# A change to a kernel

A Trainium2 kernel in Tile for eight cores. Each change is traced through the code before it is run; then its result is given, and at the end why.

## The inputs

From the reference program:

~~~python
D_MODEL = 1024
BATCH = 1
SEQ = 512
DEPTH = 2
CHUNK = 64
Q_BLOCK = 128
HEAD_DIM = 64
FOX_HEADS = 4
SB_HEADS = 4
SWA_HEADS = 8
SWA_KV_HEADS = 1
SWA_GROUP = SWA_HEADS // SWA_KV_HEADS
SWA_WINDOW = 128
WINDOW_CHUNKS = SWA_WINDOW // CHUNK
D_MIX = (FOX_HEADS + SB_HEADS + SWA_HEADS) * HEAD_DIM
FOX_W = FOX_HEADS * HEAD_DIM
SB_W = SB_HEADS * HEAD_DIM
SWA_W = SWA_HEADS * HEAD_DIM
SWA_KV_W = SWA_KV_HEADS * HEAD_DIM
IN_SPLITS = (FOX_W, FOX_W, FOX_W, FOX_HEADS, SB_W, SB_W, SB_W, SWA_W, SWA_KV_W, SWA_KV_W)
IN_COLS = sum(IN_SPLITS)
D_FF = 4 * D_MODEL
NUM_BUCKETS = 32
MAX_DISTANCE = 128
EPS = 1e-6
kernel_name = "hymba_style_fox_stickbreak_swa_sink_block"
_drawn_inputs = setup_float32
def setup_float32(seed: int = 0) -> dict:
    key = jax.random.key(0)
    ks = jax.random.split(key, 16)
    f32 = jnp.float32
    def gain(k, shape):
        return 1.0 + 0.02 * jax.random.normal(k, shape, f32)
    return {
        "x": jax.random.normal(ks[0], (BATCH, SEQ, D_MODEL), f32),
        "attn_norm_g": gain(ks[1], (DEPTH, D_MODEL)),
        "w_in": jax.random.normal(ks[2], (DEPTH, D_MODEL, IN_COLS), f32) * D_MODEL ** -0.5,
        "b_forget": jax.random.uniform(ks[3], (DEPTH, FOX_HEADS), f32, minval=1.0, maxval=4.0),
        "fox_q_norm_g": gain(ks[4], (DEPTH, HEAD_DIM)),
        "fox_k_norm_g": gain(ks[5], (DEPTH, HEAD_DIM)),
        "swa_q_norm_g": gain(ks[6], (DEPTH, HEAD_DIM)),
        "swa_k_norm_g": gain(ks[7], (DEPTH, HEAD_DIM)),
        "swa_sinks": 0.5 * jax.random.normal(ks[8], (DEPTH, SWA_HEADS), f32),
        "rel_bias": 0.5 * jax.random.normal(ks[9], (NUM_BUCKETS, SWA_HEADS), f32),
        "group_norm_g": gain(ks[10], (DEPTH, D_MIX)),
        "w_out": jax.random.normal(ks[11], (DEPTH, D_MIX, D_MODEL), f32) * D_MIX ** -0.5,
        "mlp_norm_g": gain(ks[12], (DEPTH, D_MODEL)),
        "w_up": jax.random.normal(ks[13], (DEPTH, D_MODEL, D_FF), f32) * D_MODEL ** -0.5,
        "w_down": jax.random.normal(ks[14], (DEPTH, D_FF, D_MODEL), f32) * D_FF ** -0.5,
    }
def setup_float32(seed=0):
    import zlib
    import numpy as np
    out = dict(_drawn_inputs(seed))
    spreads = {}
    factors = {'fox_q_norm_g': 8.0,
     'fox_k_norm_g': 7.959,
     'swa_q_norm_g': 5.359,
     'swa_k_norm_g': 5.168,
     'swa_sinks': 64.0,
     'group_norm_g': 3.053,
     'mlp_norm_g': 2.999}
    for name, (base, spread) in spreads.items():
        noise = np.random.default_rng([zlib.crc32(name.encode()), seed]).standard_normal(out[name].shape)
        drawn = base * np.exp(spread * noise) if base else spread * noise
        out[name] = jnp.asarray(drawn.astype(out[name].dtype))
    for name, factor in factors.items():
        out[name] = (out[name] * factor).astype(out[name].dtype)
    return out
def setup_inputs():
    return {k: jnp.asarray(v).astype(jnp.bfloat16) for k, v in setup_float32(0).items()}
~~~

## The kernel

This version passes the check below. Parts that the changes do not touch are left out, as marked.

~~~python
import math
import numpy as np
import ml_dtypes
import concourse.bass as bass
from concourse import mybir
AF = mybir.ActivationFunctionType
ALU = mybir.AluOpType
AX = mybir.AxisListType
BF = mybir.dt.bfloat16
HF = mybir.dt.float16
F32 = mybir.dt.float32
GROUPS = [list(range(8))]
NEG = -1e30
EPS = 1e-6
L = 2
def input_shard_spec():
    ax = ("core_a", "core_b", "hbm")
    return {"x": (None, ax, None), "w_up": (None, None, ax), "w_down": (None, ax, None)}
def _bucket(rel):
    half, max_exact = 16, 8
    side = np.where(rel > 0, half, 0)
    n = np.abs(rel)
    n_large = np.maximum(n, max_exact).astype(np.float32)
    large = max_exact + (
        np.log(n_large / np.float32(max_exact)).astype(np.float32)
        / np.float32(math.log(128 / max_exact))
        * np.float32(half - max_exact)
    ).astype(np.int32)
    large = np.minimum(large, half - 1)
    return side + np.where(n < max_exact, n, large)
# ... lines 31 to 62 left out
def kernel(tc, ins, outs):
# ... lines 64 to 71 left out
    tab_d = nc.dram_tensor("tab", [8, 192], BF, kind="Internal")
    def bc(ap, shape):
        return ap.to_broadcast(shape)
    with (
# ... lines 76 to 79 left out
    ):
        nc.scalar.preload_act_table_set("natural_log_exp_and_others")
        def ps(name, dt=F32):
            n = 512 if dt == F32 else 1024
            return pp.tile([128, n], dt, tag="b", name=name)
        def big8(name, shape):
            t = bigp.tile([128, 4096], HF, tag="big8", name=name)
            a = t[0:shape[0], :]
            if len(shape) == 3:
                return a.rearrange("p (a b) -> p a b", a=shape[1])
            return a.rearrange("p (a b c) -> p a b c", a=shape[1], b=shape[2])
        mm = nc.tensor.matmul
        act = nc.scalar.activation
        tt = nc.vector.tensor_tensor
        stt = nc.vector.scalar_tensor_tensor
        cb = sb.tile([128, big.shape[1]], BF, name="cb")
        cfm = sb.tile([128, 2], F32, name="cfm")
        oneh = sb.tile([32, 192], BF, name="oneh_s")
        xo = sb.tile([64, 1024], BF, name="xo")
        rel = sb.tile([32, 8], BF, name="rel")
        G = sb.tile([16, 128], BF, name="grow")
        G1 = sb.tile([32, 128], BF, name="grow1")
        G2 = sb.tile([4, 128], BF, name="grow2")
        sk = sb.tile([128, 2, 2], BF, name="sk")
        W = [sb.tile([128, 8, 385], BF, name=f"w_in{l}") for l in range(L)]
        WO = [sb.tile([128, 8, 1024], BF, name=f"w_o{l}") for l in range(L)]
        WU = [sb.tile([128, 8, 512], BF, name=f"w_u{l}") for l in range(L)]
        WD = [sb.tile([128, 4, 1024], BF, name=f"w_d{l}") for l in range(L)]
        base = pid * 64 + is_sb * 516
        hd4 = pid % 4
        def load_w_in(l):
            src = ins["w_in"][l]
            r = []
            for dst, off, n in (
                (0, base, 64), (64, pid * 64 + 1540, 64), (128, base + 256, 64),
                (192, 2052, 128), (320, base + 512, 64), (384, hd4 + 768, 1),
            ):
                sl = src[:, bass.ds(off, n)] if not isinstance(off, int) else src[:, off:off + n]
                r.append(nc.sync.dma_start(out=W[l][:, :, dst:dst + n], in_=sl.rearrange("(k p) c -> p k c", p=128)))
            return r
# ... lines 120 to 125 left out
        for i, nm in enumerate(("fox_q_norm_g", "fox_k_norm_g")):
            nc.sync.dma_start(out=G2[2 * i:2 + 2 * i, 0:64], in_=ins[nm][:, :])
        for i, nm in enumerate(("swa_q_norm_g", "swa_k_norm_g")):
# ... lines 129 to 137 left out
        def after(dmas, ins_):
            for d in dmas:
                tc.add_manual_dep(d.ins, ins_.ins.name, mybir.DependencyInfo(
                    mybir.DependencyClass.Sync, mybir.DependencyReason.DATA), reason="load order")
        def load_wo(l):
            return [nc.sync.dma_start(
                out=WO[l][64 * h:64 * h + 64, 4 * q:4 * q + 4, :],
                in_=ins["w_out"][l, 512 * h + 256 * q:512 * h + 256 * q + 256, :].rearrange("(r p) c -> p r c", p=64))
                for q in range(2) for h in range(2)]
        def load_mlp(l):
            r = []
            for q in range(2):
                r.append(nc.sync.dma_start(out=WU[l][:, 4 * q:4 * q + 4, :], in_=ins["w_up"][l, 512 * q:512 * q + 512, :].rearrange("(k p) f -> p k f", p=128)))
            for q in range(2):
                r.append(nc.sync.dma_start(out=WD[l][:, 2 * q:2 * q + 2, :], in_=ins["w_down"][l, 256 * q:256 * q + 256, :].rearrange("(k p) f -> p k f", p=128)))
            return r
        def cst(k):
            o, n = offs[k]
            return cb[:, o:o + n]
        anti, ones, cpre = cst("anti"), cst("ones"), cst("cpre")
        identity = sb.tile([128, 128], BF, name="identity")
        nc.gpsimd.memset(identity[:], 1.0)
        nc.gpsimd.affine_select(identity[:], identity[:], pattern=[[-1, 128]], compare_op=ALU.is_equal, fill=0.0, base=0, channel_multiplier=1)
        ident = identity[:]
        eps_t = sb.tile([128, 1], F32, name="eps_t")
        nc.vector.memset(eps_t[:], EPS)
        epsc = eps_t[:, 0:1]
        onef = sb.tile([1, 1], F32, name="onef")
        nc.vector.memset(onef[:], 1.0)
        def mean_sq(x, name):
            xsq = wk.tile([128, 8, 64], BF, name="xsq")
            act(xsq[:], x[:], AF.Square)
            pS = ps("pS")
            for c in range(8):
                mm(pS[:, 0:64], cst("mean"), xsq[:, c, :], start=(c == 0), stop=(c == 7), skip_group_check=True)
            mean_col(pS, xsq)
            return pS
        def mean_col(pS, xsq):
            for c in range(8):
                for h in range(2):
                    mm(pS[64 * h:64 * h + 64, 64:65], xsq[:, c, :], cst("mean")[:, 0:1], start=(c == 0), stop=(c == 7), skip_group_check=True)
        def row_scale(pS, name):
            ln = sb.tile([128, 64], F32, name="ln" + name)
            act(ln[:], pS[:, 0:64], AF.Ln, bias=epsc)
            al = sb.tile([128, 64], F32, name="al" + name)
            act(al[:], ln[:], AF.Exp, scale=-0.5)
            nc.vector.tensor_scalar(al[:], al[:], 1.0, None, ALU.min)
            return ln, al
        def row_col(pS, name):
            c = sb.tile([128, 1], F32, name="ac" + name)
            act(c[:], pS, AF.Ln, bias=epsc)
            act(c[:], c[:], AF.Exp, scale=-1.0)
            nc.vector.tensor_scalar(c[:], c[:], 1.0, None, ALU.min)
            return c
        def scaled_ms(pS, al2, name):
            so = sb.tile([128, 1], F32, name="so" + name)
            stt(so[:], pS, EPS, al2[:], ALU.add, ALU.mult)
            return so
        def send_rows(dst, x, c0, c1, gidx, al):
            for c in range(c0, c1):
                stt(dst[:, c, :], x[:, c, :], gcol[:, gidx + c:gidx + c + 1], al[:], ALU.mult, ALU.mult)
        xres = sb.tile([128, 8, 64], F32, name="xres")
        gcol = sb.tile([128, 48], F32, name="gcol")
        sqx = wk.tile([64, 1024], BF, name="sqx")
        ms0 = sb.tile([128, 1], F32, name="ms0")
        act(sqx[:], xo[:], AF.Square, scale=1.0 / 32, accum_out=ms0[0:64, :])
        act(ms0[64:128, :], ms0[0:64, :], AF.Copy)
        l0 = sb.tile([128, 1], F32, name="l0")
        act(l0[0:64, :], ms0[0:64, :], AF.Ln, bias=epsc[0:64, :])
        a0 = sb.tile([128, 1], F32, name="a0")
        act(a0[0:64, :], l0[0:64, :], AF.Exp, scale=-0.5)
        nc.vector.tensor_scalar(a0[0:64, :], a0[0:64, :], 1.0, None, ALU.min)
        xsc = sb.tile([64, 1024], HF, name="xsc")
# ... lines 211 to 218 left out
        sX = sb.tile([128, 8], F32, name="sX")
        xgX = sb.tile([128, 8, 64], HF, name="xgX")
# ... lines 221 to 231 left out
        pt = ps("pxo", BF)
# ... lines 233 to 236 left out
        dga = sb.tile([64, 64], F32, name="dga")
        nc.vector.tensor_scalar(dga[:], ident[0:64, 0:64], a0[0:64, 0:1], None, ALU.mult)
        onesf = sb.tile([64, 128], F32, name="onesf")
        nc.vector.memset(onesf[:], 1.0)
        mm(pa[:, 0:64], onesf[:], dga[:], start=True, stop=True)
        al = sb.tile([128, 64], F32, name="alx")
# ... lines 243 to 245 left out
        gA = sb.tile([128, 2], F32, name="gA")
        gB = sb.tile([128, 2], F32, name="gB")
        nc.vector.tensor_copy(gA[:], pg[:, 0:2])
        tt(gB[:], gA[:], pg[:, 2:4], ALU.mult)
        nc.vector.tensor_scalar(gA[:], gB[:], cfm[:, 0:1], cfm[:, 1:2], ALU.mult, ALU.add)
        nc.vector.tensor_scalar(gA[:], gA[:], 0.125, None, ALU.mult)
        skf = sb.tile([128, 2, 2], F32, name="skf")
        nc.vector.tensor_copy(skf[:], sk[:])
        RT = sb.tile([128, 4, 386], HF, name="RT")
        RW = RT[:, :, 0:384].rearrange("p j (g d) -> p j g d", g=6)
        VE = sb.tile([128, 4, 64], HF, name="VE")
        nc.gpsimd.memset(VE[:], 0.0)
        BR = sb.tile([128, 2, 128], BF, name="BR")
        pt = ps("ptab")
        mm(pt[0:8, 0:192], rel[:, :], oneh[:, :], start=True, stop=True)
        tab_s = sb.tile([8, 192], BF, name="tab_s")
        nc.vector.tensor_copy(tab_s[:], pt[0:8, 0:192])
        nc.sync.dma_start(out=tab_d[:, :], in_=tab_s[:])
        def toep_ap(start, np_, nf):
            a = tab_d[bass.ds(pid, 1), start:start + nf]
            return bass.AP(a.tensor, a.offset, [[1, np_], [1, nf]])
        nc.sync.dma_start(out=BR[0:64, 1, :], in_=toep_ap(0, 64, 128))
        nc.sync.dma_start(out=BR[64:128, 1, 0:64], in_=toep_ap(64, 64, 64))
# ... lines 269 to 271 left out
        late = load_wo(0) + load_mlp(0)
        pg = ps("pg3", BF)
        nc.tensor.transpose(pg[:, 0:32], G1[:, :], ident[0:32, 0:32])
        nc.vector.tensor_copy(gcol[:, 16:48], pg[:, 0:32])
        def warm(n):
            t = ps("warm")
            for _ in range(n):
                mm(t[:], cb[:, 0:128], cb[:, 0:512], start=True, stop=True, skip_group_check=True)
        def normed(l, pj, sgat, QT, KT, norm, gates, early):
            T = wk.tile([128, 4, 5], F32, name="T")
            sc = wk.tile([128, 4], F32, name="sc")
            rs = wk.tile([128, 4], F32, name="rs")
            for h in range(2):
                r = slice(64 * h, 64 * h + 64)
                nc.gpsimd.tensor_scalar(sc[r], sgat[r, h::2], EPS, None, ALU.mult)
                act(rs[r], sgat[r, h::2], AF.Ln)
            act(rs[:], rs[:], AF.Exp, scale=-0.5)
            sq = wk.tile([128, 4, 256], F32, name="sq")
            ng = len(norm)
            g0, gs = norm[0], norm[1] - norm[0]
            def squares(j):
                act(sq[:, j, :], pj[j][:, 0:256], AF.Square, scale=0.125)
                v = sq[:, j, :].rearrange("p (g d) -> p g d", g=4)
                nc.vector.tensor_reduce(T[:, j, g0::gs][:, 0:ng] if gs > 1 else T[:, j, 0:4], v[:, g0::gs] if gs > 1 else v, AX.X, ALU.add)
            def values(j):
                act(RT[:, j, 256:385], pj[j][:, 256:385], AF.Copy, scale=rs[:, j:j + 1])
            def scales(j0):
                t = T[:, j0:j0 + 2, 0:4]
                t = t if gs == 1 else t[:, :, g0::gs]
                tt(t, t, bc(sc[:, j0:j0 + 2].unsqueeze(2), [128, 2, ng]), ALU.add)
                act(t, t, AF.Ln)
                act(t, t, AF.Exp, scale=-0.5)
                if ng < 4:
                    nc.vector.tensor_copy(T[:, j0:j0 + 2, 0:4:2], bc(rs[:, j0:j0 + 2].unsqueeze(2), [128, 2, 2]))
            def turn(j):
                tt(RW[:, j, 0:4, :], pj[j][:, 0:256].rearrange("p (g d) -> p g d", g=4), bc(T[:, j, 0:4].unsqueeze(2), [128, 4, 64]), ALU.mult)
                pt = ps("pqk")
                for i in range(2):
                    mm(pt[:, 128 * i:128 * i + 128], RW[:, j, 2 * i:2 * i + 2, :], ident, start=True, stop=True, skip_group_check=True)
                r = slice(128 * j, 128 * j + 128)
                act(KT[:, r], pt[:, 128:256], AF.Copy)
                if j % 2:
                    act(QT[:, r], pt[:, 0:128], AF.Copy, scale=gA[:, l:l + 1])
                else:
                    nc.vector.tensor_scalar(QT[:, r], pt[:, 0:128], gA[:, l:l + 1], None, ALU.mult)
            warm(8)
            squares(0)
            values(0)
            squares(1)
            values(1)
            with tc.high_priority():
                scales(0)
            squares(2)
            squares(3)
            with tc.high_priority():
                scales(2)
            values(2)
            values(3)
            with tc.high_priority():
                gates()
            turn(0)
            turn(1)
            early()
            turn(2)
            turn(3)
            nc.gpsimd.tensor_copy(VE[0:64, :, :], RW[0:64, :, 4, :])
            nc.gpsimd.tensor_copy(VE[64:128, 1:4, :], RW[64:128, 0:3, 4, :])
        def swa_logits(QT, KT):
            zr = ps("zr")
            mm(zr[:, 0:128], anti, BR[:, 0, :], start=True, stop=False, skip_group_check=True)
            mm(zr[:, 128:512], anti, bc(BR[:, 1:2, :], [128, 3, 128]), start=False, stop=False, skip_group_check=True)
            for c in range(8):
                j, o = c // 2, c % 2
                q = QT[64:128, 64 * c:64 * c + 64]
                if o:
                    mm(zr[64:128, 128 * j:128 * j + 128], q, KT[64:128, 64 * c - 64:64 * c + 64], start=False, stop=True, skip_group_check=True)
                else:
                    mm(zr[0:64, 128 * j:128 * j + 64], q, KT[64:128, 64 * c:64 * c + 64], start=False, stop=True, skip_group_check=True)
                    if c:
                        mm(zr[0:64, 128 * j + 64:128 * j + 128], q, KT[64:128, 64 * c - 64:64 * c], start=False, stop=True, skip_group_check=True)
            return zr
        def swa_max(l, zr):
            mx = wk.tile([128, 4], F32, name="mx")
            nc.vector.tensor_reduce(mx[:], zr[:].rearrange("p (j k) -> p j k", j=4), AX.X, ALU.max)
            nm = wk.tile([128, 4], F32, name="nm")
            nc.vector.tensor_scalar(nm[:], mx[:], skf[:, 0, l:l + 1], -1.0, ALU.max, ALU.mult)
            return nm
        def swa_exp(l, zr, nm):
            es = wk.tile([128, 4], F32, name="es")
            act(es[:], nm[:], AF.Exp, bias=skf[:, 0, l:l + 1])
            P = wk.tile([128, 512], HF, name="Ps")
            sm = wk.tile([128, 4], F32, name="sms")
            for j in range(4):
                act(P[:, 128 * j:128 * j + 128], zr[:, 128 * j:128 * j + 128], AF.Exp, bias=nm[:, j:j + 1], accum_out=sm[:, j:j + 1])
            tt(sm[:], sm[:], es[:], ALU.add)
            nc.vector.reciprocal(sm[:], sm[:])
            return P, sm
        def swa_flip(P, rs):
            pt = ps("pts")
            for j in range(4):
                dg = wk.tile([128, 128], HF, name=f"dgs{j}")
                nc.vector.tensor_scalar(dg[:], ident, rs[:, j:j + 1], None, ALU.mult)
                mm(pt[:, 128 * j:128 * j + 128], P[:, 128 * j:128 * j + 128], dg[:], start=True, stop=True, skip_group_check=True)
            PT = wk.tile([128, 512], HF, name="PTs")
            act(PT[:, 0:256], pt[:, 0:256], AF.Copy)
            nc.vector.tensor_copy(PT[:, 256:512], pt[:, 256:512])
            return PT
        def swa_out(PT, po):
            for c in range(8):
                j = c // 2
                o = po[64:128, 64 * c:64 * c + 64]
                p = PT[:, 64 * c:64 * c + 64]
                mm(o, RW[:, j, 4, :] if c % 2 else VE[:, j, :], p, start=True, stop=True, skip_group_check=True)
        def send(po, msg):
            nc.vector.tensor_copy(msg[:, 256:512], po[:, 256:512])
            act(msg[:, 0:256], po[:, 0:256], AF.Copy)
        def fox(l, pj, sgat, QT, KT, msg):
            nch = wk.tile([128, 2, 4], BF, name="nch")
            def gates():
                f1 = wk.tile([128, 4], F32, name="f1")
                nc.vector.tensor_scalar(f1[:], RT[:, :, 384], skf[:, 1, l:l + 1], -1.0, ALU.add, ALU.mult)
                f2 = wk.tile([128, 4], F32, name="f2")
                nc.vector.tensor_scalar(f2[:], f1[:], 30.0, None, ALU.min)
                act(f2[:], f2[:], AF.Exp)
                act(f2[:], f2[:], AF.Ln, bias=1.0)
                nlf = wk.tile([128, 4], F32, name="nlf")
                tt(nlf[:], f1[:], f2[:], ALU.max)
                nh = wk.tile([128, 2, 4], BF, name="nh")
                nc.vector.tensor_copy(nh[:, 0, :], nlf[:])
                tt(nh[:, 1, :], nlf[:], nh[:, 0, :], ALU.subtract)
                pc = ps("pc")
                mm(pc[:, 0:4], cpre, nh[:, 0, :], start=True, stop=False, skip_group_check=True)
                mm(pc[:, 0:4], cpre, nh[:, 1, :], start=False, stop=False, skip_group_check=True)
                for i in range(3):
                    for h in range(2):
                        mm(pc[:, i + 1:4], ones, bc(nh[:, h, i:i + 1], [128, 3 - i]), start=False, stop=(i == 2 and h == 1), skip_group_check=True)
                nc.vector.tensor_copy(nch[:, 0, :], pc[:, 0:4])
                tt(nch[:, 1, :], pc[:, 0:4], nch[:, 0, :], ALU.subtract)
            nmf, smf = wk.tile([128, 4], F32, name="nmf"), wk.tile([128, 4], F32, name="smf")
            def logits(j):
                n = 128 * (j + 1)
                z = ps("zrow")
                mm(z[:, 128 * j:n], ident, cst("masku"), start=True, stop=False, skip_group_check=True)
                mm(z[:, 0:n], QT[0:64, 128 * j:n], KT[0:64, 0:n], start=False, stop=False, skip_group_check=True)
                for i in range(j + 1):
                    for h in range(2):
                        mm(z[:, 128 * i:128 * i + 128], bc(nch[:, h, i:i + 1], [128, 128]), ident, start=False, stop=(i == j and h == 1), skip_group_check=True)
                return z
            def top(j, z):
                nc.vector.tensor_reduce(nmf[:, j:j + 1], z[:, 0:128 * (j + 1)], AX.X, ALU.max, negate=True)
            def soft(j, z):
                n = 128 * (j + 1)
                P = wk.tile([128, 512], HF, name=f"Pf{j}")
                act(P[:, 0:n], z[:, 0:n], AF.Exp, bias=nmf[:, j:j + 1], accum_out=smf[:, j:j + 1])
                return P
            def diag(j):
                nc.vector.reciprocal(smf[:, j:j + 1], smf[:, j:j + 1])
                dg = wk.tile([128, 128], HF, name=f"dgf{j}")
                nc.vector.tensor_scalar(dg[:], ident, smf[:, j:j + 1], None, ALU.mult)
                return dg
            def flip(j, P, dg):
                n = 128 * (j + 1)
                pt = ps("ptf")
                for i in range(j + 1):
                    mm(pt[:, 128 * i:128 * i + 128], P[:, 128 * i:128 * i + 128], dg[:], start=True, stop=True, skip_group_check=True)
                PT = wk.tile([128, 512], HF, name=f"PT{j}")
                h = n // 2
                if j > 1:
                    act(PT[:, 0:h], pt[:, 0:h], AF.Copy)
                    nc.vector.tensor_copy(PT[:, h:n], pt[:, h:n])
                elif j:
                    nc.vector.tensor_copy(PT[:, 0:n], pt[:, 0:n])
                else:
                    act(PT[:, 0:n], pt[:, 0:n], AF.Copy)
                return PT
            def out_of(j, PT):
                for i in range(j + 1):
                    mm(po[0:64, 128 * j:128 * j + 128], RW[:, i, 5, :], PT[:, 128 * i:128 * i + 128], start=(i == 0), stop=(i == j), skip_group_check=True)
            zs = [None] * 4
            def early():
                zs[0] = logits(0)
                zs[1] = logits(1)
            normed(l, pj, sgat, QT, KT, (0, 1, 2, 3), gates, early)
            top(0, zs[0])
            top(1, zs[1])
            z3 = logits(3)
            zr = swa_logits(QT, KT)
            z2 = logits(2)
            P0 = soft(0, zs[0])
            P1 = soft(1, zs[1])
            d0 = diag(0)
            d1 = diag(1)
            f0 = flip(0, P0, d0)
            f1 = flip(1, P1, d1)
            top(3, z3)
            nm = swa_max(l, zr)
            P3 = soft(3, z3)
            top(2, z2)
            d3 = diag(3)
            f3 = flip(3, P3, d3)
            P2 = soft(2, z2)
            Ps, rs = swa_exp(l, zr, nm)
            d2 = diag(2)
            po = ps("po")
            out_of(0, f0)
            out_of(1, f1)
            f2 = flip(2, P2, d2)
            out_of(3, f3)
            fs = swa_flip(Ps, rs)
            out_of(2, f2)
            swa_out(fs, po)
            send(po, msg)
            warm(10)
        def stick(l, pj, sgat, QT, KT, msg):
            def logits(j):
                n = 128 * (j + 1)
                z = ps("zT")
                for i in range(j + 1):
                    mm(z[:, 128 * i:128 * i + 128], KT[0:64, 128 * i:128 * i + 128], QT[0:64, 128 * j:n], start=(i == 0), stop=False, skip_group_check=True)
                mm(z[:, 128 * j:n], ident, cst("masks"), start=False, stop=True, skip_group_check=True)
                return z
            def soft1(j, z):
                n = 128 * (j + 1)
                a = wk.tile([128, 512], F32, name=f"az{j % 2}")
                nc.vector.tensor_scalar(a[:, 0:n], z[:, 0:n], 30.0, None, ALU.min)
                act(a[:, 0:n], a[:, 0:n], AF.Exp)
                act(a[:, 0:n], a[:, 0:n], AF.Ln, bias=1.0)
                return a
            def soft2(j, z, a):
                n = 128 * (j + 1)
                lt = wk.tile([128, 512], HF, name=f"Pf{j}")
                stt(lt[:, 0:n], z[:, 0:n], 60000.0, a[:, 0:n], ALU.min, ALU.max)
                return lt
            def sums(j, z, ls):
                for i in range(j + 1):
                    lt = ls[:, 128 * i:128 * i + 128]
                    mm(z[:, 128 * i:128 * i + 128], cst("ntri"), lt, start=False, stop=(i == j), skip_group_check=True)
                    if i:
                        mm(z[:, 0:128 * i], cst("nones"), bc(lt.unsqueeze(1), [128, i, 128]), start=False, stop=(i == j), skip_group_check=True)
            def weights(j, z):
                n = 128 * (j + 1)
                p = wk.tile([128, 512], HF, name=f"PT{j}")
                act(p[:, 0:n], z[:, 0:n], AF.Exp)
                return p
            def out_of(j, p):
                for i in range(j + 1):
                    mm(po[0:64, 128 * j:128 * j + 128], RW[:, i, 5, :], p[:, 128 * i:128 * i + 128], start=(i == 0), stop=(i == j), skip_group_check=True)
            normed(l, pj, sgat, QT, KT, (1, 3), lambda: None, lambda: None)
            z3 = logits(3)
            z2 = logits(2)
            zr = swa_logits(QT, KT)
            z1 = logits(1)
            z0 = logits(0)
            a3 = soft1(3, z3)
            a2 = soft1(2, z2)
            nm = swa_max(l, zr)
            l3 = soft2(3, z3, a3)
            sums(3, z3, l3)
            l2 = soft2(2, z2, a2)
            Ps, rs = swa_exp(l, zr, nm)
            sums(2, z2, l2)
            w3 = weights(3, z3)
            a1 = soft1(1, z1)
            a0 = soft1(0, z0)
            fs = swa_flip(Ps, rs)
            po = ps("po")
            out_of(3, w3)
            w2 = weights(2, z2)
            l1 = soft2(1, z1, a1)
            l0 = soft2(0, z0, a0)
            sums(1, z1, l1)
            sums(0, z0, l0)
            swa_out(fs, po)
            out_of(2, w2)
            w1 = weights(1, z1)
            w0 = weights(0, z0)
            out_of(1, w1)
            out_of(0, w0)
            send(po, msg)
            warm(10)
        hT = hX.rearrange("p c r f -> p c (r f)")
        xcur = xres
        sgat = sX
        for l in range(L):
            pj = [ps(f"pj{j}") for j in range(4)]
            for ks in ((0, 1), (2, 3), (4, 5), (6, 7)):
                for j in range(4):
                    for k in ks:
                        mm(pj[j][:, 0:385], hT[:, k, 128 * j:128 * j + 128], W[l][:, k, :], start=(k == 0), stop=(k == 7))
            if l == 0:
                late += load_w_in(1)
            else:
                late = load_wo(1) + load_mlp(1)
                after(late, last_d)
            QT = sb.tile([128, 512], HF, name=f"QT{l}")
            KT = sb.tile([128, 512], HF, name=f"KT{l}")
            msg = sb.tile([128, 512], HF, name=f"msg{l}")
            with tc.If(pid < 4) as cmp:
                fox(l, pj, sgat, QT, KT, msg)
            with cmp.Else():
                stick(l, pj, sgat, QT, KT, msg)
            oR = sb.tile([128, 8, 64], HF, name=f"oR{l}")
            with tc.collective(replica_groups=GROUPS, shared_outs=[oR[:]], sems=1) as cc:
                inc = cc.remote_dma_broadcast_einops(
                    oR[:], msg[:].rearrange("p (s f) -> p s f", s=8), remote_sem=cc.sems[0], rearrange="R p S f -> S p R f")
                cc.wait_inc(cc.sems[0], inc, acquire=[oR[:]])
            sq = wk.tile([128, 8, 64], BF, name="sqo")
            tt(sq[:, 0:4], oR[:, 0:4], oR[:, 0:4], ALU.mult)
            act(sq[:, 4:8], oR[:, 4:8], AF.Square)
            og = wk.tile([128, 8, 64], HF, name="og")
            nc.gpsimd.tensor_tensor(og[:], oR[:], bc(gcol[:, 16 + 16 + 8 * l:16 + 24 + 8 * l].unsqueeze(2), [128, 8, 64]), ALU.mult)
            pgn = ps("pgn")
            for i in range(4):
                mm(pgn[:, 0:128], cst("mfull"), sq[:, i::4, :], start=(i == 0), stop=False, skip_group_check=True)
            for i in range(4):
                mm(pgn[:, 0:64], cst("mswa"), sq[:, 4 + i, :], start=False, stop=False, skip_group_check=True)
                mm(pgn[:, 64:128], cst("mswa"), sq[:, i, :], start=False, stop=(i == 3), skip_group_check=True)
            warm(5)
            Tl = wk.tile([128, 2, 64], F32, name="Tl")
            Tg = wk.tile([128, 2, 64], HF, name="Tg")
            act(Tl[:].rearrange("p a f -> p (a f)"), pgn[:, 0:128], AF.Ln, bias=epsc)
            act(Tg[:], Tl[:], AF.Exp, scale=-0.5)
            mix = wk.tile([128, 2, 4, 64], HF, name="mix")
            tt(mix[:], og[:].rearrange("p (a r) f -> p a r f", a=2), bc(Tg[:].unsqueeze(2), [128, 2, 4, 64]), ALU.mult)
            mixf = mix[:].rearrange("p a r f -> p (a r) f")
            xm = sb.tile([128, 8, 64], F32, name=f"xm{l}")
            xg = sb.tile([128, 8, 64], HF, name=f"xg{l}")
            hM = big8(f"hM{l}", [128, 8, 8, 64])
            with tc.collective(replica_groups=GROUPS, shared_outs=[hM], sems=4) as cc:
                for p in range(4):
                    px = ps("px")
                    for c in (2 * p, 2 * p + 1):
                        for R in range(8):
                            mm(px[:, 64 * (c % 2):64 * (c % 2) + 64], WO[l][:, R, 128 * c:128 * c + 128], mixf[:, R, :],
                               start=(R == 0), stop=(R == 7), skip_group_check=True)
                    s = slice(2 * p, 2 * p + 2)
                    tt(xm[:, s, :], px[:, 0:128].rearrange("p (c f) -> p c f", c=2), xcur[:, s, :], ALU.add)
# ... lines 609 to 613 left out
            r2 = sb.tile([128, 64], F32, name=f"r2{l}")
            act(r2[:], lnm[:], AF.Exp, scale=-1.0)
            a2 = sb.tile([128, 64], F32, name=f"a2{l}")
            stt(a2[:], al[:], 256.0, al[:], ALU.mult, ALU.mult)
            ia = sb.tile([128, 64], F32, name=f"ia{l}")
# ... lines 619 to 626 left out
            U = []
            for f in range(4):
                u = wk.tile([128, 512], HF, name=f"u{f}")
# ... lines 630 to 632 left out
            D = big8(f"D{l}", [128, 8, 8, 64])
            DR = big8(f"DR{l}", [128, 8, 8, 64])
            xn = sb.tile([128, 8, 64], F32, name=f"xn{l}")
            last = l == L - 1
            if not last:
                hN = big8(f"hN{l}", [128, 8, 8, 64])
                sG = sb.tile([128, 8], F32, name=f"sG{l}")
                xgn = sb.tile([128, 8, 64], HF, name=f"xgn{l}")
                shared = [DR, hN, sG[:]]
                nsem = 9
            else:
                yT = sb.tile([128, 8, 64], BF, name="yT")
                yrow = sb.tile([64, 4, 256], BF, name="yrow")
                yp = [bigp.tile([128, 4096], BF, tag="big8", name=f"yall{p}")[0:64, :].rearrange("p (a b c) -> p a b c", a=2, b=8) for p in range(2)]
# ... lines 647 to 649 left out
            xs = wk.tile([128, 8, 64], BF, name="xs")
            with tc.collective(replica_groups=GROUPS, shared_outs=shared, sems=nsem) as cc:
# ... lines 652 to 664 left out
                def total(p):
# ... lines 666 to 669 left out
                    t = wk.tile([128, 2, 64], F32, name="t")
# ... lines 671 to 679 left out
                        py = ps("py", BF)
# ... lines 681 to 713 left out
~~~

## The check

Each version is built for the chip and then run in the instruction-level simulator with its race detector on. The run must end, and the outputs must be finite and agree with the reference within bounds. A version can fail by a data race, a semaphore race, a deadlock, NaN or inf, wrong values, a read of memory that it has not written, or a refusal by the build. The simulator fills memory that was never written with NaN and refuses most reads of bytes that still belong to an earlier tile. Tile gives a tile its slot at its first write; tiles of one tag take their slots in the order in which the code first writes them, while other ready work may be reordered; a deadlock over slots is found when the kernel is built.

## Change 1, to the kernel above

~~~diff
--- before.py
+++ after.py
@@ -277,7 +277,7 @@
             t = ps("warm")
             for _ in range(n):
                 mm(t[:], cb[:, 0:128], cb[:, 0:512], start=True, stop=True, skip_group_check=True)
-        def normed(l, pj, sgat, QT, KT, norm, gates, early):
+        def normed(l, pj, sgat, QT, KT, norm, gate):
             T = wk.tile([128, 4, 5], F32, name="T")
             sc = wk.tile([128, 4], F32, name="sc")
             rs = wk.tile([128, 4], F32, name="rs")
@@ -295,51 +295,74 @@
                 nc.vector.tensor_reduce(T[:, j, g0::gs][:, 0:ng] if gs > 1 else T[:, j, 0:4], v[:, g0::gs] if gs > 1 else v, AX.X, ALU.add)
             def values(j):
                 act(RT[:, j, 256:385], pj[j][:, 256:385], AF.Copy, scale=rs[:, j:j + 1])
-            def scales(j0):
+            def scale_arg(j0):
                 t = T[:, j0:j0 + 2, 0:4]
                 t = t if gs == 1 else t[:, :, g0::gs]
                 tt(t, t, bc(sc[:, j0:j0 + 2].unsqueeze(2), [128, 2, ng]), ALU.add)
-                act(t, t, AF.Ln)
-                act(t, t, AF.Exp, scale=-0.5)
                 if ng < 4:
                     nc.vector.tensor_copy(T[:, j0:j0 + 2, 0:4:2], bc(rs[:, j0:j0 + 2].unsqueeze(2), [128, 2, 2]))
+                return t
+            def apply(j):
+                tt(RW[:, j, 0:4, :], pj[j][:, 0:256].rearrange("p (g d) -> p g d", g=4), bc(T[:, j, 0:4].unsqueeze(2), [128, 4, 64]), ALU.mult)
             def turn(j):
-                tt(RW[:, j, 0:4, :], pj[j][:, 0:256].rearrange("p (g d) -> p g d", g=4), bc(T[:, j, 0:4].unsqueeze(2), [128, 4, 64]), ALU.mult)
                 pt = ps("pqk")
                 for i in range(2):
                     mm(pt[:, 128 * i:128 * i + 128], RW[:, j, 2 * i:2 * i + 2, :], ident, start=True, stop=True, skip_group_check=True)
-                r = slice(128 * j, 128 * j + 128)
-                act(KT[:, r], pt[:, 128:256], AF.Copy)
+                return pt
+            def key(j, pt):
+                act(KT[:, 128 * j:128 * j + 128], pt[:, 128:256], AF.Copy)
+            def query(j, pt):
                 if j % 2:
-                    act(QT[:, r], pt[:, 0:128], AF.Copy, scale=gA[:, l:l + 1])
+                    act(QT[:, 128 * j:128 * j + 128], pt[:, 0:128], AF.Copy, scale=gA[:, l:l + 1])
                 else:
-                    nc.vector.tensor_scalar(QT[:, r], pt[:, 0:128], gA[:, l:l + 1], None, ALU.mult)
-            warm(8)
+                    nc.vector.tensor_scalar(QT[:, 128 * j:128 * j + 128], pt[:, 0:128], gA[:, l:l + 1], None, ALU.mult)
+            warm(6)
             squares(0)
+            squares(1)
             values(0)
-            squares(1)
-            values(1)
-            with tc.high_priority():
-                scales(0)
+            t0 = scale_arg(0)
             squares(2)
             squares(3)
-            with tc.high_priority():
-                scales(2)
+            act(t0, t0, AF.Ln)
+            values(1)
+            act(t0, t0, AF.Exp, scale=-0.5)
+            t2 = scale_arg(2)
             values(2)
+            apply(0)
+            q0 = turn(0)
+            act(t2, t2, AF.Ln)
             values(3)
-            with tc.high_priority():
-                gates()
-            turn(0)
-            turn(1)
-            early()
-            turn(2)
-            turn(3)
+            act(t2, t2, AF.Exp, scale=-0.5)
+            apply(1)
+            q1 = turn(1)
+            zr = swa_bias()
+            warm(1)
+            gate[0]()
+            apply(2)
+            q2 = turn(2)
+            gate[1]()
+            key(0, q0)
+            gate[2]()
+            query(0, q0)
+            key(1, q1)
+            apply(3)
+            q3 = turn(3)
+            query(1, q1)
+            gate[3]()
+            query(2, q2)
+            key(2, q2)
+            key(3, q3)
+            query(3, q3)
+            gate[4]()
             nc.gpsimd.tensor_copy(VE[0:64, :, :], RW[0:64, :, 4, :])
             nc.gpsimd.tensor_copy(VE[64:128, 1:4, :], RW[64:128, 0:3, 4, :])
-        def swa_logits(QT, KT):
+            return zr
+        def swa_bias():
             zr = ps("zr")
             mm(zr[:, 0:128], anti, BR[:, 0, :], start=True, stop=False, skip_group_check=True)
             mm(zr[:, 128:512], anti, bc(BR[:, 1:2, :], [128, 3, 128]), start=False, stop=False, skip_group_check=True)
+            return zr
+        def swa_logits(zr, QT, KT):
             for c in range(8):
                 j, o = c // 2, c % 2
                 q = QT[64:128, 64 * c:64 * c + 64]
@@ -349,7 +372,6 @@
                     mm(zr[0:64, 128 * j:128 * j + 64], q, KT[64:128, 64 * c:64 * c + 64], start=False, stop=True, skip_group_check=True)
                     if c:
                         mm(zr[0:64, 128 * j + 64:128 * j + 128], q, KT[64:128, 64 * c - 64:64 * c], start=False, stop=True, skip_group_check=True)
-            return zr
         def swa_max(l, zr):
             mx = wk.tile([128, 4], F32, name="mx")
             nc.vector.tensor_reduce(mx[:], zr[:].rearrange("p (j k) -> p j k", j=4), AX.X, ALU.max)
@@ -363,42 +385,52 @@
             sm = wk.tile([128, 4], F32, name="sms")
             for j in range(4):
                 act(P[:, 128 * j:128 * j + 128], zr[:, 128 * j:128 * j + 128], AF.Exp, bias=nm[:, j:j + 1], accum_out=sm[:, j:j + 1])
+            return P, sm, es
+        def swa_diag(sm, es):
             tt(sm[:], sm[:], es[:], ALU.add)
             nc.vector.reciprocal(sm[:], sm[:])
-            return P, sm
-        def swa_flip(P, rs):
+            r = []
+            for j in range(4):
+                dg = wk.tile([128, 128], HF, name=f"dgs{j}")
+                nc.vector.tensor_scalar(dg[:], ident, sm[:, j:j + 1], None, ALU.mult)
+                r.append(dg)
+            return r
+        def swa_flip(P, dgs):
             pt = ps("pts")
             for j in range(4):
-                dg = wk.tile([128, 128], HF, name=f"dgs{j}")
-                nc.vector.tensor_scalar(dg[:], ident, rs[:, j:j + 1], None, ALU.mult)
-                mm(pt[:, 128 * j:128 * j + 128], P[:, 128 * j:128 * j + 128], dg[:], start=True, stop=True, skip_group_check=True)
+                mm(pt[:, 128 * j:128 * j + 128], P[:, 128 * j:128 * j + 128], dgs[j][:], start=True, stop=True, skip_group_check=True)
             PT = wk.tile([128, 512], HF, name="PTs")
-            act(PT[:, 0:256], pt[:, 0:256], AF.Copy)
-            nc.vector.tensor_copy(PT[:, 256:512], pt[:, 256:512])
-            return PT
+            return pt, PT
+        def half(PT, pt, n, which):
+            h = n // 2
+            if which == 0:
+                act(PT[:, 0:h], pt[:, 0:h], AF.Copy)
+            else:
+                nc.vector.tensor_copy(PT[:, h:n], pt[:, h:n])
         def swa_out(PT, po):
             for c in range(8):
                 j = c // 2
                 o = po[64:128, 64 * c:64 * c + 64]
                 p = PT[:, 64 * c:64 * c + 64]
                 mm(o, RW[:, j, 4, :] if c % 2 else VE[:, j, :], p, start=True, stop=True, skip_group_check=True)
-        def send(po, msg):
-            nc.vector.tensor_copy(msg[:, 256:512], po[:, 256:512])
-            act(msg[:, 0:256], po[:, 0:256], AF.Copy)
         def fox(l, pj, sgat, QT, KT, msg):
             nch = wk.tile([128, 2, 4], BF, name="nch")
-            def gates():
-                f1 = wk.tile([128, 4], F32, name="f1")
+            f1 = wk.tile([128, 4], F32, name="f1")
+            f2 = wk.tile([128, 4], F32, name="f2")
+            nlf = wk.tile([128, 4], F32, name="nlf")
+            nh = wk.tile([128, 2, 4], BF, name="nh")
+            def gate0():
                 nc.vector.tensor_scalar(f1[:], RT[:, :, 384], skf[:, 1, l:l + 1], -1.0, ALU.add, ALU.mult)
-                f2 = wk.tile([128, 4], F32, name="f2")
                 nc.vector.tensor_scalar(f2[:], f1[:], 30.0, None, ALU.min)
+            def gate1():
                 act(f2[:], f2[:], AF.Exp)
+            def gate2():
                 act(f2[:], f2[:], AF.Ln, bias=1.0)
-                nlf = wk.tile([128, 4], F32, name="nlf")
+            def gate3():
                 tt(nlf[:], f1[:], f2[:], ALU.max)
-                nh = wk.tile([128, 2, 4], BF, name="nh")
                 nc.vector.tensor_copy(nh[:, 0, :], nlf[:])
                 tt(nh[:, 1, :], nlf[:], nh[:, 0, :], ALU.subtract)
+            def gate4():
                 pc = ps("pc")
                 mm(pc[:, 0:4], cpre, nh[:, 0, :], start=True, stop=False, skip_group_check=True)
                 mm(pc[:, 0:4], cpre, nh[:, 1, :], start=False, stop=False, skip_group_check=True)
@@ -430,58 +462,57 @@
                 nc.vector.tensor_scalar(dg[:], ident, smf[:, j:j + 1], None, ALU.mult)
                 return dg
             def flip(j, P, dg):
-                n = 128 * (j + 1)
                 pt = ps("ptf")
                 for i in range(j + 1):
                     mm(pt[:, 128 * i:128 * i + 128], P[:, 128 * i:128 * i + 128], dg[:], start=True, stop=True, skip_group_check=True)
-                PT = wk.tile([128, 512], HF, name=f"PT{j}")
-                h = n // 2
-                if j > 1:
-                    act(PT[:, 0:h], pt[:, 0:h], AF.Copy)
-                    nc.vector.tensor_copy(PT[:, h:n], pt[:, h:n])
-                elif j:
-                    nc.vector.tensor_copy(PT[:, 0:n], pt[:, 0:n])
-                else:
-                    act(PT[:, 0:n], pt[:, 0:n], AF.Copy)
-                return PT
+                return pt, wk.tile([128, 512], HF, name=f"PT{j}")
             def out_of(j, PT):
                 for i in range(j + 1):
                     mm(po[0:64, 128 * j:128 * j + 128], RW[:, i, 5, :], PT[:, 128 * i:128 * i + 128], start=(i == 0), stop=(i == j), skip_group_check=True)
-            zs = [None] * 4
-            def early():
-                zs[0] = logits(0)
-                zs[1] = logits(1)
-            normed(l, pj, sgat, QT, KT, (0, 1, 2, 3), gates, early)
-            top(0, zs[0])
-            top(1, zs[1])
+            zr = normed(l, pj, sgat, QT, KT, (0, 1, 2, 3), (gate0, gate1, gate2, gate3, gate4))
+            swa_logits(zr, QT, KT)
             z3 = logits(3)
-            zr = swa_logits(QT, KT)
+            nm = swa_max(l, zr)
             z2 = logits(2)
-            P0 = soft(0, zs[0])
-            P1 = soft(1, zs[1])
-            d0 = diag(0)
-            d1 = diag(1)
-            f0 = flip(0, P0, d0)
-            f1 = flip(1, P1, d1)
+            z1 = logits(1)
+            z0 = logits(0)
+            warm(3)
             top(3, z3)
-            nm = swa_max(l, zr)
+            Ps, sm, es = swa_exp(l, zr, nm)
+            top(2, z2)
+            top(1, z1)
+            top(0, z0)
             P3 = soft(3, z3)
-            top(2, z2)
+            dgs = swa_diag(sm, es)
+            ptS, PTS = swa_flip(Ps, dgs)
+            P2 = soft(2, z2)
             d3 = diag(3)
-            f3 = flip(3, P3, d3)
-            P2 = soft(2, z2)
-            Ps, rs = swa_exp(l, zr, nm)
+            pt3, PT3 = flip(3, P3, d3)
+            half(PTS, ptS, 512, 0)
+            half(PTS, ptS, 512, 1)
+            P1 = soft(1, z1)
             d2 = diag(2)
             po = ps("po")
-            out_of(0, f0)
-            out_of(1, f1)
-            f2 = flip(2, P2, d2)
-            out_of(3, f3)
-            fs = swa_flip(Ps, rs)
-            out_of(2, f2)
-            swa_out(fs, po)
-            send(po, msg)
-            warm(10)
+            swa_out(PTS, po)
+            pt2, PT2 = flip(2, P2, d2)
+            half(PT3, pt3, 512, 0)
+            half(PT3, pt3, 512, 1)
+            P0 = soft(0, z0)
+            d1 = diag(1)
+            pt1, PT1 = flip(1, P1, d1)
+            out_of(3, PT3)
+            half(PT2, pt2, 384, 0)
+            half(PT2, pt2, 384, 1)
+            d0 = diag(0)
+            pt0, PT0 = flip(0, P0, d0)
+            out_of(2, PT2)
+            nc.vector.tensor_copy(PT1[:, 0:256], pt1[:, 0:256])
+            act(PT0[:, 0:128], pt0[:, 0:128], AF.Copy)
+            nc.vector.tensor_copy(msg[:, 256:512], po[:, 256:512])
+            out_of(1, PT1)
+            out_of(0, PT0)
+            act(msg[:, 0:256], po[:, 0:256], AF.Copy)
+            warm(8)
         def stick(l, pj, sgat, QT, KT, msg):
             def logits(j):
                 n = 128 * (j + 1)
@@ -490,13 +521,15 @@
                     mm(z[:, 128 * i:128 * i + 128], KT[0:64, 128 * i:128 * i + 128], QT[0:64, 128 * j:n], start=(i == 0), stop=False, skip_group_check=True)
                 mm(z[:, 128 * j:n], ident, cst("masks"), start=False, stop=True, skip_group_check=True)
                 return z
-            def soft1(j, z):
+            def clip(j, z):
                 n = 128 * (j + 1)
                 a = wk.tile([128, 512], F32, name=f"az{j % 2}")
                 nc.vector.tensor_scalar(a[:, 0:n], z[:, 0:n], 30.0, None, ALU.min)
-                act(a[:, 0:n], a[:, 0:n], AF.Exp)
-                act(a[:, 0:n], a[:, 0:n], AF.Ln, bias=1.0)
                 return a
+            def e(j, a):
+                act(a[:, 0:128 * (j + 1)], a[:, 0:128 * (j + 1)], AF.Exp)
+            def ln1(j, a):
+                act(a[:, 0:128 * (j + 1)], a[:, 0:128 * (j + 1)], AF.Ln, bias=1.0)
             def soft2(j, z, a):
                 n = 128 * (j + 1)
                 lt = wk.tile([128, 512], HF, name=f"Pf{j}")
@@ -516,39 +549,52 @@
             def out_of(j, p):
                 for i in range(j + 1):
                     mm(po[0:64, 128 * j:128 * j + 128], RW[:, i, 5, :], p[:, 128 * i:128 * i + 128], start=(i == 0), stop=(i == j), skip_group_check=True)
-            normed(l, pj, sgat, QT, KT, (1, 3), lambda: None, lambda: None)
+            zr = normed(l, pj, sgat, QT, KT, (1, 3), [lambda: None] * 5)
             z3 = logits(3)
             z2 = logits(2)
-            zr = swa_logits(QT, KT)
+            swa_logits(zr, QT, KT)
             z1 = logits(1)
             z0 = logits(0)
-            a3 = soft1(3, z3)
-            a2 = soft1(2, z2)
+            warm(3)
+            a3 = clip(3, z3)
+            a2 = clip(2, z2)
+            e(3, a3)
             nm = swa_max(l, zr)
+            e(2, a2)
+            ln1(3, a3)
+            ln1(2, a2)
             l3 = soft2(3, z3, a3)
+            a1 = clip(1, z1)
+            a0 = clip(0, z0)
             sums(3, z3, l3)
             l2 = soft2(2, z2, a2)
-            Ps, rs = swa_exp(l, zr, nm)
+            e(1, a1)
             sums(2, z2, l2)
-            w3 = weights(3, z3)
-            a1 = soft1(1, z1)
-            a0 = soft1(0, z0)
-            fs = swa_flip(Ps, rs)
-            po = ps("po")
-            out_of(3, w3)
-            w2 = weights(2, z2)
+            e(0, a0)
+            ln1(1, a1)
+            ln1(0, a0)
+            Ps, sm, es = swa_exp(l, zr, nm)
             l1 = soft2(1, z1, a1)
             l0 = soft2(0, z0, a0)
             sums(1, z1, l1)
             sums(0, z0, l0)
-            swa_out(fs, po)
-            out_of(2, w2)
+            w3 = weights(3, z3)
+            dgs = swa_diag(sm, es)
+            ptS, PTS = swa_flip(Ps, dgs)
+            w2 = weights(2, z2)
+            po = ps("po")
+            out_of(3, w3)
+            half(PTS, ptS, 512, 0)
+            half(PTS, ptS, 512, 1)
             w1 = weights(1, z1)
             w0 = weights(0, z0)
+            swa_out(PTS, po)
+            out_of(2, w2)
+            nc.vector.tensor_copy(msg[:, 256:512], po[:, 256:512])
             out_of(1, w1)
             out_of(0, w0)
-            send(po, msg)
-            warm(10)
+            act(msg[:, 0:256], po[:, 0:256], AF.Copy)
+            warm(8)
         hT = hX.rearrange("p c r f -> p c (r f)")
         xcur = xres
         sgat = sX
@@ -566,10 +612,13 @@
             QT = sb.tile([128, 512], HF, name=f"QT{l}")
             KT = sb.tile([128, 512], HF, name=f"KT{l}")
             msg = sb.tile([128, 512], HF, name=f"msg{l}")
+            ordered = {mybir.EngineType.PE, mybir.EngineType.DVE, mybir.EngineType.Activation}
             with tc.If(pid < 4) as cmp:
-                fox(l, pj, sgat, QT, KT, msg)
+                with tc.manual_schedule(engines=ordered):
+                    fox(l, pj, sgat, QT, KT, msg)
             with cmp.Else():
-                stick(l, pj, sgat, QT, KT, msg)
+                with tc.manual_schedule(engines=ordered):
+                    stick(l, pj, sgat, QT, KT, msg)
             oR = sb.tile([128, 8, 64], HF, name=f"oR{l}")
             with tc.collective(replica_groups=GROUPS, shared_outs=[oR[:]], sems=1) as cc:
                 inc = cc.remote_dma_broadcast_einops(
~~~

### Trace

1. Hunks in order.
- `normed` is re-cut into `scale_arg`, `apply`, `turn`, `key`, `query` and five gate calls. It touches T, RW, QT, KT, the pj banks, the `pqk` banks and an early `zr` bank.
- `swa_bias` is split from `swa_logits`; both touch bank `zr`.
- `swa_exp`, `swa_diag`, `swa_flip` and `half` are split. They touch sm, es, dgs0..3, PTs and bank `pts`.
- In fox, the gates are split (f1, f2, nlf, nh, nch, `pc`) and the body is reordered (z0..z3, Pf, PT, dgf, po, msg).
- In stick, `soft1` becomes `clip`, `e` and `ln1` on tags `az0` and `az1`, and the body is reordered.
- Both branches are wrapped in `tc.manual_schedule(engines=ordered)` for PE, DVE and Activation.

2. `normed`: is T read before it is written? `scale_arg(0)` follows `squares(0)` and `squares(1)`; `scale_arg(2)` follows `squares(2)` and `squares(3)`. The Ln and Exp on `t0` both precede `apply(0)`, and those on `t2` precede `apply(2)`. In stick, norm (1, 3) gives gs = 2, so `t` is columns 1 and 3, while the `rs` copy fills columns 0 and 2. The view `t0` is disjoint from that copy. All four columns exist before `apply`.

3. Gates: `gate0` reads `RT[:, :, 384]` for all four j. `values(0)`, `values(1)`, `values(2)` and `values(3)` all stand before `gate[0]()`. f2 goes clip, Exp, Ln, max in order, and `gate4` fills nch before the first `logits`. The stick list holds five lambdas, matching the indices 0 to 4.

4. `key` and `query` keep the old slices and scales. All eight calls precede `gate[4]()`, so `swa_logits` and `logits` read full QT and KT.

5. `zr`: does work between bias and logits disturb its bits? The first bias matmul has `start=True`, which by the Trainium skill's PSUM page clears the bank's written bits in the quadrants it covers. The second, with `start=False`, overwrites columns 128 to 511. `warm`, `q2`, `q3`, `pc` and the z tiles are other tiles, and two live PSUM tiles hold different banks. The later `start=False` logits therefore add onto the bias.

6. PSUM slots, tag "b", with at most eight banks. Fox: at `q0`, pj0 is spent after `apply(0)`, leaving pj1..3 and q0 (4). At `q1`: pj2, pj3, q0, q1 (4). `zr` makes 5 and `warm` 6. At `q2`: pj3, q0, q1, zr, q2 (5). At `pc` only zr is still needed. zr, z3..z0 and warm make 6, plus pc until nch is copied. Later, po joins z1, z0, pts and pt3 (5). `pt2` is written while `pt3` still awaits its halves: at most 6. Stick peaks at zr, z3..z0 and warm, then z3..z0, pts and po, also 6. No first write needs a bank whose last reader comes later.

7. po: fox copies `po[:, 256:512]` after `swa_out`, `out_of(3)` and `out_of(2)`, which finish those columns. `out_of(1)` then writes the same bank while DVE may read it. That is a same-bank pair on two engines within one tensor, which Tile serializes. `start=True` clears only bits of groups already closed. Columns 0 to 255 are copied after `out_of(0)`. Stick has the same shape.

8. Softmax halves: `half` with 512 gives 0:256 and 256:512; with 384 it gives 0:192 and 192:384. PT1 gets 0:256 and PT0 gets 0:128. Every column that `out_of` reads is written. `diag(j)` always follows `soft(j)`, and `soft(j)` follows `top(j)`. `swa_diag` receives the sm and es returned by `swa_exp`.

9. Stick sums: z3 receives `sums(3)` after `soft2(3)` reads it, and `weights(3)` comes after. The same holds for j = 2, 1, 0. Values match the old formula.

10. SBUF tags under a fixed order. `clip` uses `name=f"az{j % 2}"`, so a3 and a1 share `az1`, and a2 and a0 share `az0`. DVE order in stick is clip(3), clip(2), swa_max, `l3 = soft2(3, z3, a3)`, `a1 = clip(1, z1)`, `a0 = clip(0, z0)`, then `l2 = soft2(2, z2, a2)`.
- az1: a3 is last read by `soft2(3)`, before clip(1). This reuse is safe.
- az0: a2 is last read by `soft2(2)`, yet clip(0), the first write of a0, comes earlier on the same engine.

Before the change, `a0 = soft1(0, z0)` stood after `l2`. Is there a second slot for `az0`?

11. The pool line giving wk its `bufs` is in lines 76 to 79, which are left out. With one slot, clip(0) waits for a2's release, a2's release waits for `soft2(2)`, and `soft2(2)` stands behind clip(0) in the DVE order that `manual_schedule` fixes. That is a cycle inside one engine. With two slots, clip(0) takes the second and nothing waits.

12. Printed sizes bear on the slot count. Bytes per partition:
- W, WO, WU, WD for two layers: 12320 + 32768 + 16384 + 16384 = 77856.
- Other visible sb tiles: xo, xsc, RT, xres, xgX, QT/KT/msg (6144), oR, xm (4096), xg, xn (4096), yrow, constants (about 2560) and small ones, about 41700.
- big8 is 8192 a slot. In the last layer D, DR and two yall tiles appear to be live together, suggesting four slots, 32768.
- wk, one set: sqx 2048, sq 4096, Pf 4096, PT 4096, az 4096, u 4096, and Ps, PTs, dgs, dgf, sqo, og, mix, xs and others, about 32000.

One wk set gives about 184300 bytes. Two give about 216300, against about 208 KiB = 212992 usable, as the Trainium skill's SBUF page states. With three big8 slots two sets would fit. The total is not exact, since lines are missing, but it leans to one slot. The hand rotation `j % 2` and the numbered names `dgs{j}`, `Pf{j}`, `u{f}` read the same way.

13. Other wk tags under the fixed order: Pf3..Pf0, PT3..PT0, dgs, dgf, Ps, PTs, T, sc, rs, sq, nm, mx, es and sms are each first written at most once per branch. Reuse in the next layer follows the last reader. Only `az0` inverts.

14. Weighing. Values, PSUM banks, written bits and branch operands close. The one open fault is the `az0` reuse: `a0 = clip(0, z0)` ahead of `l2 = soft2(2, z2, a2)`. If wk has one slot per tag, as the sizes suggest, the build meets it on every schedule as a slot deadlock, before any simulation. If wk has two, nothing else found would stop the version, and the riskiest access becomes the po copy, closed by Tile's same-bank serialization. The forecast is a deadlock found at build, with real doubt because the pool line is unseen.

Verdict before the run: it deadlocks (chance of passing: 36 in 100).

### Result

The version deadlocked.

~~~text
concourse.bass_interp.DeadlockException: Deadlock detected!
Tile zT_654 (needed by I-655, InstMatmult from kernel.py::521) is waiting for a slot of tag 'b' of pool 'ps' (bufs=8); all of that tag's slots are held by pj0_265, pj1_266, pj2_267, pj3_268, zT_628, zT_634, zT_650, zr_605.
If the tiles on a line above must be live at the same time, raise bufs= for their tag or give some of them another tag.
Core 0, ins I-656, InstMatmult from kernel.py::522 deadlocked waiting for instruction I-655, InstMatmult from kernel.py::521 to start in instruction I-656
Core 0, ins I-658, InstMatmult from kernel.py::279 deadlocked waiting for instruction I-655, InstMatmult from kernel.py::521 to start in instruction I-658
Core 0, ins I-658, InstMatmult from kernel.py::279 deadlocked waiting for instruction I-656, InstMatmult from kernel.py::522 to start in instruction I-658
Core 0, ins I-659, InstMatmult from kernel.py::279 deadlocked waiting for instruction I-655, InstMatmult from kernel.py::521 to start in instruction I-659
Core 0, ins I-659, InstMatmult from kernel.py::279 deadlocked waiting for instruction I-658, InstMatmult from kernel.py::279 to start in instruction I-659
Core 0, ins I-660, InstMatmult from kernel.py::279 deadlocked waiting for instruction I-659, InstMatmult from kernel.py::279 to start in instruction I-660
Core 0, ins I-678, InstTensorScalarPtr from kernel.py::527 deadlocked waiting for instruction I-656, InstMatmult from kernel.py::522 to complete in instruction I-678
Core 0, ins I-679, InstMatmult from kernel.py::541 deadlocked waiting for instruction I-660, InstMatmult from kernel.py::279 to start in instruction I-679
Core 0, ins I-680, InstMatmult from kernel.py::541 deadlocked waiting for instruction I-679, InstMatmult from concourse/kernels
~~~

## Trying a fix

The message says that z0's bank, `zT_654`, finds all eight slots of tag `b` held: pj0 to pj3, z3, z2, z1 and zr. The pj tiles are used in both arms and are still held here, so step 6 frees them too early; stick has four banks, not eight. Under `manual_schedule`, PE keeps `logits(0)` before `warm(3)` and all `sums`. The z banks stay live until `weights`. Only zr can go, yet Activation keeps `swa_exp` behind `e(0, a0)`, which needs z0. That is the cycle. Once z0 had zr's bank, `warm(3)` would wait for z3, whose `sums(3)` stands behind it. A repair can let zr go before anything needs z0, and put the warm bank before z1. Step 10's `az0` inversion likely blocks as well with one wk slot, so `clip(0, z0)` belongs after `l2`.

~~~diff
--- before.py
+++ after.py
@@ -554,7 +554,7 @@
             z2 = logits(2)
             swa_logits(zr, QT, KT)
+            warm(3)
             z1 = logits(1)
             z0 = logits(0)
-            warm(3)
             a3 = clip(3, z3)
             a2 = clip(2, z2)
@@ -564,9 +564,10 @@
             ln1(3, a3)
             ln1(2, a2)
+            Ps, sm, es = swa_exp(l, zr, nm)
             l3 = soft2(3, z3, a3)
             a1 = clip(1, z1)
-            a0 = clip(0, z0)
             sums(3, z3, l3)
             l2 = soft2(2, z2, a2)
+            a0 = clip(0, z0)
             e(1, a1)
             sums(2, z2, l2)
@@ -574,5 +575,4 @@
             ln1(1, a1)
             ln1(0, a0)
-            Ps, sm, es = swa_exp(l, zr, nm)
             l1 = soft2(1, z1, a1)
             l0 = soft2(0, z0, a0)
~~~

With four pj banks held, zr, z3, z2 and warm fill eight; z1 follows warm, and z0 follows zr, which `swa_exp` now frees without z0. `pts` then takes z3's bank after `weights(3)`, and po takes z2's after `weights(2)`. `clip(0)` follows a2's last read. Fox stays within eight by waits that resolve in order. No tile is added, so SBUF is unchanged. The remaining doubt is a hidden fault in unseen lines or beyond the arms. Chance of passing: 85 in 100.

The patched version passed the check.

The pass confirms that the patched orders let every bank be had; the patched version was not run on a chip. It cures the wait cycle and keeps the fixed schedule. Given up is the early `clip(0)`, and `swa_exp` now precedes `e(1)` and `e(0)`. "put the warm bank before z1" is not a necessity: behind z1 but ahead of z0 it could take zr's bank. Moving `clip(0)` guesses at wk's left-out pool line; no run tested it alone.

## Why change 1 failed

Under a fixed engine order, a tile's first write may wait only for a slot whose last use does not itself wait on that write, directly or behind other work. The rule follows from slots being given at the first write, combined with the order that `manual_schedule` holds. Before the change, `swa_exp` stood ahead of `soft1(0, z0)` and the engines were free to reorder, so `zr`, and then z3 through `sums(3)` and `weights(3)`, could go first.

On a chip. The build stops while the instructions are being ordered, so no program exists and nothing reaches a chip.

The trace in hindsight. A deadlock was forecast, but by a wrong cause: the `az0` reuse, not the PSUM slots. Step 6 is false: "leaving pj1..3 and q0 (4)" and "Stick peaks at zr, z3..z0 and warm", at "6". With all four pj held, that set without warm is already 4 + 4 + 1 = 9. "No first write needs a bank whose last reader comes later" is false for z0. In step 14, "Values, PSUM banks, written bits and branch operands close" is false of the PSUM banks, "The one open fault is the `az0` reuse" is false, and "If wk has two, nothing else found would stop the version" overlooks a wait that does not depend on wk. Steps 11 and 12 rested on the left-out pool line. No printed line of the message names an `az0` wait, though the message is cut off, and the patched version moves `clip(0)` behind `l2`, so its pass does not settle that doubt.

To carry over. When `manual_schedule` fixes engine orders inside an If arm, count, tag by tag, the tiles first written before the If and used in either arm or after it as held through the arm, then check that each further tile's slot, `warm` included, is freed by work that does not itself wait on that tile.
